# Stick-breaking score matmuls of mixer 0 split over both row halves of the PE array, using half-swapped copies of q and k made by SBUF-to-SBUF DMA

A Trainium2 kernel in raw Bass, reviewed for correctness before it was run.

## The reference

~~~python
import math
import jax, jax.numpy as jnp
from jax import lax
import numpy as np
D_MODEL = 1024
BATCH = 1
SEQ = 512
DEPTH = 2
CHUNK = 64
GLA_HEADS = 4
GLA_DK = 64
GLA_DV = 128
GLA_GATE_RANK = 16
GLA_TAU = 16.0
SB_HEADS = 8
SB_DIM = 64
SB_BLOCK = 128
C_HEADS = 16
C_KV_HEADS = 4
C_DIM = 64
SWA_WINDOW = 128
N_WIN_CHUNKS = SWA_WINDOW // CHUNK
T5_BUCKETS = 32
T5_MAX_DIST = 128
D_FF = 2816
CONV_WIDTH = 3
EPS = 1e-6
AB_SPLITS = [GLA_HEADS * GLA_DK, GLA_HEADS * GLA_DK, GLA_HEADS * GLA_DV,
             GLA_HEADS * GLA_DV, GLA_GATE_RANK,
             SB_HEADS * SB_DIM, SB_HEADS * SB_DIM, SB_HEADS * SB_DIM]
AB_IN = sum(AB_SPLITS)
AB_OUT_IN = GLA_HEADS * GLA_DV + SB_HEADS * SB_DIM
C_SPLITS = [C_HEADS * C_DIM, C_KV_HEADS * C_DIM, C_KV_HEADS * C_DIM]
C_IN = sum(C_SPLITS)
kernel_name = "hybrid_gla_stickbreak_swa_convffn"
def rms_norm(x, g):
    xf = x.astype(jnp.float32)
    y = xf * lax.rsqrt(jnp.mean(xf * xf, axis=-1, keepdims=True) + EPS)
    return (y * g.astype(jnp.float32)).astype(x.dtype)
def split_cols(t, sizes):
    return jnp.split(t, np.cumsum(sizes)[:-1].tolist(), axis=-1)
def gla_chunk_causal(q, k, v, log_a):
    B, T, H, K = q.shape
    V = v.shape[-1]
    n_chunks = T // CHUNK
    f = lambda t: t.astype(jnp.float32).reshape(B, n_chunks, CHUNK, H, t.shape[-1])
    q, k, v, log_a = f(q), f(k), f(v), f(log_a)
    cum = jnp.cumsum(log_a, axis=2)
    total = cum[:, :, -1]
    kv = jnp.einsum('bclhk,bclhv->bchkv', k * jnp.exp(total[:, :, None] - cum), v)
    def step(state, inp):
        decay, kv_c = inp
        state = decay[..., None] * state + kv_c
        return state, state
    _, states = lax.scan(step, jnp.zeros((B, H, K, V), jnp.float32),
                         (jnp.moveaxis(jnp.exp(total), 1, 0), jnp.moveaxis(kv, 1, 0)))
    states = jnp.moveaxis(states, 0, 1)
    o = jnp.einsum('bclhk,bchkv->bclhv', q, states)
    return o.reshape(B, T, H, V)
def stick_breaking(q, k, v):
    B, T, H, Dh = q.shape
    n_blocks = T // SB_BLOCK
    scale = Dh ** -0.5
    qb = q.reshape(B, n_blocks, SB_BLOCK, H, Dh).transpose(1, 0, 3, 2, 4)
    kpos = jnp.arange(T)
    def block(args):
        qi, i = args
        z = jnp.einsum('bhqd,bkhd->bhqk', qi, k).astype(jnp.float32) * scale
        qpos = i * SB_BLOCK + jnp.arange(SB_BLOCK)
        mask = kpos[None, :] < qpos[:, None]
        log_beta = jax.nn.log_sigmoid(z)
        log_1m = jnp.where(mask, jax.nn.log_sigmoid(-z), 0.0)
        suffix = lax.cumsum(log_1m, axis=3, reverse=True) - log_1m
        w = jnp.where(mask, jnp.exp(log_beta + suffix), 0.0)
        return jnp.einsum('bhqk,bkhd->bqhd', w.astype(v.dtype), v)
    out = lax.map(block, (qb, jnp.arange(n_blocks)))
    return out.transpose(1, 0, 2, 3, 4).reshape(B, T, H, Dh)
def t5_bucket(rel):
    nb = T5_BUCKETS // 2
    max_exact = nb // 2
    n = np.abs(rel)
    large = max_exact + (np.log(np.maximum(n, 1) / max_exact)
                         / math.log(T5_MAX_DIST / max_exact) * (nb - max_exact)).astype(np.int32)
    large = np.minimum(large, nb - 1)
    return (np.where(rel > 0, nb, 0) + np.where(n < max_exact, n, large)).astype(np.int32)
def band_keys(t, n_chunks):
    parts = []
    for off in range(N_WIN_CHUNKS - 1, -1, -1):
        parts.append(jnp.pad(t, ((0, 0), (off, 0), (0, 0), (0, 0), (0, 0)))[:, :n_chunks])
    return jnp.concatenate(parts, axis=2)
def swa_gqa_sinks(q, k, v, sinks, rel_bias):
    B, T, Hq, Dh = q.shape
    Hkv = k.shape[2]
    G = Hq // Hkv
    L = CHUNK
    W = N_WIN_CHUNKS * L
    n_chunks = T // L
    qc = q.reshape(B, n_chunks, L, Hkv, G, Dh)
    kw = band_keys(k.reshape(B, n_chunks, L, Hkv, Dh), n_chunks)
    vw = band_keys(v.reshape(B, n_chunks, L, Hkv, Dh), n_chunks)
    s = jnp.einsum('bcqhgd,bckhd->bchgqk', qc, kw).astype(jnp.float32) * (Dh ** -0.5)
    rel = np.arange(W)[None, :] - ((N_WIN_CHUNKS - 1) * L + np.arange(L)[:, None])
    bias = rel_bias.astype(jnp.float32)[t5_bucket(rel)]
    bias = bias.transpose(2, 0, 1).reshape(Hkv, G, L, W)
    offs = (N_WIN_CHUNKS - 1) - np.arange(W) // L
    valid = (np.arange(n_chunks)[:, None] - offs[None, :]) >= 0
    s = jnp.where(valid[None, :, None, None, None, :], s + bias, -1e30)
    sink = jnp.broadcast_to(sinks.astype(jnp.float32).reshape(1, 1, Hkv, G, 1, 1),
                            s.shape[:-1] + (1,))
    p = jax.nn.softmax(jnp.concatenate([s, sink], axis=-1), axis=-1)[..., :-1]
    o = jnp.einsum('bchgqk,bckhd->bcqhgd', p.astype(v.dtype), vw)
    return o.reshape(B, T, Hq, Dh)
def mixer_gla_sb(h, w_in, w_gate2, b_gate, gla_norm, w_out):
    B, T, _ = h.shape
    qa, ka, va, ra, ga, qb, kb, vb = split_cols(h @ w_in, AB_SPLITS)
    log_a = jax.nn.log_sigmoid((ga @ w_gate2 + b_gate).astype(jnp.float32)) / GLA_TAU
    hd = lambda t, n: t.reshape(B, T, n, -1)
    o_a = gla_chunk_causal(hd(qa, GLA_HEADS) * (GLA_DK ** -0.5), hd(ka, GLA_HEADS),
                           hd(va, GLA_HEADS), hd(log_a, GLA_HEADS))
    o_a = o_a * lax.rsqrt(jnp.mean(o_a * o_a, axis=-1, keepdims=True) + EPS)
    o_a = o_a.reshape(B, T, -1) * gla_norm.astype(jnp.float32)
    o_a = (o_a * jax.nn.silu(ra.astype(jnp.float32))).astype(h.dtype)
    o_b = stick_breaking(hd(qb, SB_HEADS), hd(kb, SB_HEADS), hd(vb, SB_HEADS))
    return jnp.concatenate([o_a, o_b.reshape(B, T, -1).astype(h.dtype)], axis=-1) @ w_out
def mixer_swa(h, w_qkv, sinks, w_out, rel_bias):
    B, T, _ = h.shape
    q, k, v = split_cols(h @ w_qkv, C_SPLITS)
    o = swa_gqa_sinks(q.reshape(B, T, C_HEADS, C_DIM), k.reshape(B, T, C_KV_HEADS, C_DIM),
                      v.reshape(B, T, C_KV_HEADS, C_DIM), sinks, rel_bias)
    return o.reshape(B, T, -1) @ w_out
def conv_ffn(h, w_up, conv_w, conv_b, w_down):
    T = h.shape[1]
    u = h @ w_up
    up = jnp.pad(u, ((0, 0), (CONV_WIDTH - 1, 0), (0, 0)))
    c = conv_b + sum(up[:, i:i + T] * conv_w[i] for i in range(CONV_WIDTH))
    g, val = jnp.split(c, 2, axis=-1)
    return (jax.nn.gelu(g) * val) @ w_down
def setup_inputs(seed: int = 0) -> dict:
    key = jax.random.key(seed)
    ks = jax.random.split(key, 20)
    n_even = (DEPTH + 1) // 2
    n_odd = DEPTH // 2
    f32 = jnp.float32
    def w(k, shape, fan_in):
        return jax.random.normal(k, shape, f32) * fan_in ** -0.5
    def gain(k, shape):
        return 1.0 + 0.05 * jax.random.normal(k, shape, f32)
    return {
        "x": jax.random.normal(ks[0], (BATCH, SEQ, D_MODEL), f32),
        "norm_mix": gain(ks[1], (DEPTH, D_MODEL)),
        "norm_ffn": gain(ks[2], (DEPTH, D_MODEL)),
        "norm_final": gain(ks[3], (D_MODEL,)),
        "ab_w_in": w(ks[4], (n_even, D_MODEL, AB_IN), D_MODEL),
        "ab_w_gate2": w(ks[5], (n_even, GLA_GATE_RANK, GLA_HEADS * GLA_DK), GLA_GATE_RANK),
        "ab_b_gate": 0.1 * jax.random.normal(ks[6], (n_even, GLA_HEADS * GLA_DK), f32),
        "ab_gla_norm": gain(ks[7], (n_even, GLA_HEADS * GLA_DV)),
        "ab_w_out": w(ks[8], (n_even, AB_OUT_IN, D_MODEL), AB_OUT_IN),
        "c_w_qkv": w(ks[9], (n_odd, D_MODEL, C_IN), D_MODEL),
        "c_sinks": 0.5 * jax.random.normal(ks[10], (n_odd, C_HEADS), f32),
        "c_w_out": w(ks[11], (n_odd, C_HEADS * C_DIM, D_MODEL), C_HEADS * C_DIM),
        "rel_bias": 0.5 * jax.random.normal(ks[12], (T5_BUCKETS, C_HEADS), f32),
        "ffn_w_up": w(ks[13], (DEPTH, D_MODEL, 2 * D_FF), D_MODEL),
        "ffn_conv_w": w(ks[14], (DEPTH, CONV_WIDTH, 2 * D_FF), CONV_WIDTH),
        "ffn_conv_b": 0.01 * jax.random.normal(ks[15], (DEPTH, 2 * D_FF), f32),
        "ffn_w_down": w(ks[16], (DEPTH, D_FF, D_MODEL), D_FF),
    }
def reference(x, norm_mix, norm_ffn, norm_final, ab_w_in, ab_w_gate2, ab_b_gate,
              ab_gla_norm, ab_w_out, c_w_qkv, c_sinks, c_w_out, rel_bias,
              ffn_w_up, ffn_conv_w, ffn_conv_b, ffn_w_down):
    for layer in range(DEPTH):
        i = layer // 2
        h = rms_norm(x, norm_mix[layer])
        if layer % 2 == 0:
            x = x + mixer_gla_sb(h, ab_w_in[i], ab_w_gate2[i], ab_b_gate[i],
                                 ab_gla_norm[i], ab_w_out[i])
        else:
            x = x + mixer_swa(h, c_w_qkv[i], c_sinks[i], c_w_out[i], rel_bias)
        h = rms_norm(x, norm_ffn[layer])
        x = x + conv_ffn(h, ffn_w_up[layer], ffn_conv_w[layer], ffn_conv_b[layer],
                         ffn_w_down[layer])
    return rms_norm(x, norm_final)
_drawn_inputs = setup_inputs
def setup_inputs(seed=0):
    import zlib
    import numpy as np
    out = dict(_drawn_inputs(seed))
    spreads = {}
    factors = {'ab_b_gate': 2.734, 'c_sinks': 8.0, 'ffn_conv_b': 5.589}
    for name, (base, spread) in spreads.items():
        noise = np.random.default_rng([zlib.crc32(name.encode()), seed]).standard_normal(out[name].shape)
        drawn = base * np.exp(spread * noise) if base else spread * noise
        out[name] = __import__('jax').numpy.asarray(drawn.astype(out[name].dtype))
    for name, factor in factors.items():
        out[name] = (out[name] * factor).astype(out[name].dtype)
    return out
~~~

## The kernel before

This version passed the check below.

Parts that the change does not touch are left out, as marked.

~~~python
from contextlib import ExitStack
import numpy as np
import concourse.bass as bass
from concourse import mybir
F32 = mybir.dt.float32
F32R = mybir.dt.float32r
BF16 = mybir.dt.bfloat16
ACT = mybir.ActivationFunctionType
ALU = mybir.AluOpType
AX = mybir.AxisListType
P = 128
T = 512
D = 1024
KC = D // P
TT = T // P
LAYERS = 2
CHUNK = 64
NCH = T // CHUNK
GH, GK, GV = 4, 64, 128
RANK = 16
TAU = 16.0
SH, SD = 8, 64
CH, CKV, CD = 16, 4, 64
DFF = 2816
FC = DFF // P
EPS = 1e-6
NEG = -1e30
RAW = 4
SPL = 2
UC = KC * P
# ... lines 31 to 33 left out
KG = GH * GK + RANK
# ... lines 35 to 37 left out
UP = 2 * FC
DRAIN = 3
DN = (6, 6, 5, 5)
DOFF = (0, 6, 12, 17)
# ... lines 42 to 48 left out
U_END = U_DN1 + 4 * KC
# ... lines 50 to 84 left out
def mix0_order():
    q, k = parts_of([0]), parts_of([1])
    fill = q[:4] + k[:4] + q[4:] + k[4:] + parts_of(range(2, N0))
    fill += out_parts(0, (4, 5, 6)) + out_parts(1, (4, 5, 6)) + out_parts(0, (7,)) + out_parts(1, (7,))
    return merged(fill + out_parts(0, range(4)) + out_parts(1, range(4)), EVENTS0)
EVENTS1 = ((2, "split", 2), (6, "ssq", 0), (10, "rinv", 0), (10, "split", 3), (21, "split", 4), (26, "s", 0),
           (26, "split", 5), (28, "s_exp", 0), (32, "s", 1), (33, "split", 6), (33, "split", 7), (36, "s_norm", 0),
           (45, "s_exp", 1), (50, "split", 8), (51, "s", 2), (51, "s_norm", 1), (53, "s_exp", 2), (53, "t", 0),
           (58, "s_norm", 2), (58, "split", 9), (61, "s", 3), (61, "t", 1), (68, "s", 4), (70, "s_exp", 3),
           (70, "t", 2), (70, "s_exp", 4), (70, "s_norm", 3), (71, "split", 10), (76, "s_norm", 4),
           (77, "split", 11), (78, "t", 3), (79, "split", 12), (80, "s", 5), (83, "t", 4), (83, "s_exp", 5),
           (88, "o", 0), (89, "o", 1), (92, "split", 13), (92, "o", 2), (92, "s_norm", 5), (93, "o", 3),
           (96, "o", 4), (96, "t", 5), (96, "s", 6), (97, "o", 5), (98, "s", 7), (104, "split", 14),
           (105, "s_norm", 6), (105, "s_exp", 6), (106, "s_norm", 7), (106, "s_exp", 7), (107, "t", 6),
           (109, "t", 7), (110, "o", 6), (111, "o", 7))
def mix1_order():
    fill = parts_of(range(N1))
    for c in range(3):
        fill += out_parts(c, range(6))
    return merged(fill + [step for c in range(3) for step in out_parts(c, (6, 7))], EVENTS1)
SEQ0, SEQ1 = mix0_order(), mix1_order()
SPL1 = 3
THIRD0, THIRD1 = 2, 3
U_TWO = 20
def slot(u):
    if u < U_TWO:
        return (0, 1, THIRD0)[u % 3]
    return (U_MIX1 % 2, (U_MIX1 + 1) % 2, THIRD1)[(u - U_MIX1) % 3] if U_MIX1 <= u < U_UP1 else u % SPL
def slot_free(u):
    last = [k for k in range(u) if slot(k) == slot(u)]
    return max(last[-1] + 1 if last else 0, U_UP0 if slot(u) == THIRD1 else 0)
S_GAIN = 0
S_GLA = S_GAIN + 5 * KC
S_CONV = S_GLA + GH
S_SINK = S_CONV + LAYERS * UP * 4
S_END = S_SINK + CH // 2
ZOFF = (0, 512, 1024, 896)
ZW = (512, 384, 256, 128)
ZN = 1280
def trunk(nc, xT, w_mix0, w_mix1, w_up, w_down, small, wg2, bias, out):
    ctx = ExitStack()
    with ctx:
        def sb(name, shape, dt=F32, where=ctx):
            return where.enter_context(nc.sbuf_tensor(name, shape, dt))
        def sem(name):
            return ctx.enter_context(nc.semaphore(name))
        par = sb("par", [P, S_END])
        rinv_col = sb("rinv_col", [P, TT])
        var_col = sb("var_col", [P, TT])
        mhalf = sb("mhalf", [P, TT])
        eps_col = sb("eps_col", [P, 1])
        gelu_warm = sb("gelu_warm", [P, 1])
        sb("filler", [P, 32])
        x = sb("x", [P, KC, T])
        h_hi = sb("h_hi", [P, KC, T], F32R)
        h_lo = sb("h_lo", [P, KC, T], F32R)
        w_raw = [sb(f"w_raw{r}", [P, UC]) for r in range(RAW)]
        w_hi = [sb(f"w_hi{s}", [P, UC], F32R) for s in range(SPL)]
        w_lo = [sb(f"w_lo{s}", [P, UC], F32R) for s in range(SPL)]
        rinv = sb("rinv", [P, T])
        ssq = sb("ssq", [P, T])
        sq = sb("sq", [P, T])
        ident = sb("ident", [P, P])
        ones = sb("ones", [P, P])
        diag = sq
        m0 = ExitStack()
        def s0(name, shape, dt=F32):
            return sb(name, shape, dt, m0)
        ident_bf = s0("ident_bf", [P, P], BF16)
        negmask = s0("negmask", [P, P], BF16)
        negtri = s0("negtri", [P, P], F32R)
        negones = s0("negones", [P, P], F32R)
        tri_f = s0("tri_f", [P, P])
        tri16 = s0("tri16", [P, P])
        early = ExitStack()
        w_hi.append(sb("w_hi_early", [P, UC], F32R, early))
        w_lo.append(sb("w_lo_early", [P, UC], F32R, early))
        early.close()
        raT = s0("raT", [P, GH, T])
        qbT = s0("qbT", [P, SH // 2, T])
        kbT = s0("kbT", [P, SH // 2, T])
        vb = s0("vb", [P, TT, SH * SD])
        va = s0("va", [P, TT, GH * GV])
        qaT = s0("qaT", [P, GH // 2, T])
        sbE = s0("sbE", [P, ZN])
        sbS = s0("sbS", [P, ZN])
        sbW = s0("sbW", [P, ZN])
# ... lines 172 to 184 left out
        st = [b[:, 0:2, :].rearrange("p a t -> p (a t)").rearrange("p (c v) -> p c v", c=NCH)
              for b in (qbT, kbT)]
        oF = va
        gq = [b[:, :].rearrange("p (a t) -> p a t", a=2) for b in (gE, gL)]
# ... lines 189 to 216 left out
        ps = ctx.enter_context(nc.psum_tensor("ps", [P, 8, T], F32))
        zs = ps[:, 4:7, :].rearrange("p b t -> p (b t)")
        B_O = 7
        B_RES = 4
        B_G = 2
        B_Z = 4
        g_banks = ps[:, B_G:B_G + 2, :].rearrange("p b t -> p (b t)")
        B_SSQ, B_RINV = 6, 7
        B_SC, B_T, B_PV = 2, 4, 6
        w_loaded = [sem(f"w_loaded{r}") for r in range(RAW)]
        w_hi_ready = sem("w_hi_ready")
        w_lo_ready = sem("w_lo_ready")
        unit_done = sem("unit_done")
        b_half = sem("b_half")
        x_loaded = [sem(f"x_loaded{i}") for i in range(4)]
        par_loaded = sem("par_loaded")
        wg2_loaded = sem("wg2_loaded")
        bias_loaded = sem("bias_loaded")
        consts = sem("consts")
        consts_dve = sem("consts_dve")
        sq_ready = sem("sq_ready")
        ssq_added = sem("ssq_added")
        hi_ready = sem("hi_ready")
        lo_ready = sem("lo_ready")
        x_updated = sem("x_updated")
        ssq_col = sem("ssq_col")
        var_ready = sem("var_ready")
        rcol_ready = sem("rcol_ready")
        diag_ready = sem("diag_ready")
        rbc_done = sem("rbc_done")
        rinv_ready = sem("rinv_ready")
        a_taken = sem("a_taken")
        b_taken = sem("b_taken")
        sb_z = sem("sb_z")
        sb_abs = sem("sb_abs")
        sb_e = sem("sb_e")
        sb_ln = sem("sb_ln")
        sb_sp = sem("sb_sp")
        sb_hi = sem("sb_hi")
        sb_lo = sem("sb_lo")
        sb_sum = sem("sb_sum")
        sb_w = sem("sb_w")
        sb_pv = sem("sb_pv")
        oc_hi_ready = sem("oc_hi_ready")
        oc_lo_ready = sem("oc_lo_ready")
        silu_done = sem("silu_done")
        g_t = sem("g_t")
        g_tcopy = sem("g_tcopy")
        g_z = sem("g_z")
        g_abs = sem("g_abs")
        g_e = sem("g_e")
        g_ln = sem("g_ln")
        g_log = sem("g_log")
        g_sum = sem("g_sum")
        g_total = sem("g_total")
# ... lines 272 to 319 left out
        B_PARTS = {"vb": 4, "va": 4, "kg": 3, "v": 2}
        B_COLS = {"vb": SH * SD, "va": GH * GV, "kg": KG, "v": CKV * CD}
        def a_before(units, u):
            return sum(n not in B_PARTS for n, _ in units[:u])
        def a_bank0(a):
# ... lines 325 to 337 left out
        def b_order(a):
            return (a % 2, 1 - a % 2, 2, 3)
        A_MIX0, B_MIX0 = a_before(MIX0, N0), b_before(MIX0, N0)
        N_CONSTS = 16
        WARM = 14
        NADD = KC + 1
        TH = T // 2
        def tok_half(half):
            return slice(half * TH, half * TH + TH)
        def last_w(t, k):
            return t[:, :, :].rearrange("p c t -> p (c t)")[:, DOFF[k] * P:(DOFF[k] + DN[k]) * P]
        B_LAST = (0, 1)
        B_RBC = (7, 4)
        SSQ_AT, RBC_AT, EARLY = 5, 14, 5
        def x_pair(i):
            return xT[:, 2 * i * T:(2 * i + 2) * T].rearrange("p (c t) -> p c t", t=T)
        def o1_psum(b):
            return ps[:, B_PV + b, :].rearrange("p (c e q) -> p e c q", e=2, q=CHUNK)
        def by_head(t):
            return t.rearrange("p (h c) -> p h c", h=2)
        def o1_half(t, g, b):
            return t[:, 2 * g:2 * g + 2, b * T // 2:(b + 1) * T // 2].rearrange("p e (c q) -> p e c q", q=CHUNK)
        block = ctx.enter_context(nc.Block())
        @block.sync
        def _(sp):
            def unit(u, r, src, cols=UC):
                sp.wait_ge(w_lo_ready, u - (RAW - 1))
                sp.dma_start(w_raw[r][:, 0:cols], src).then_inc(w_loaded[r], 16)
            def one(t, i):
                return t[bass.ds(i, 1)].rearrange("o p c -> (o p) c")
            for u in range(RAW):
                sp.dma_start(w_raw[u][:, :], w_mix0[u]).then_inc(w_loaded[u], 16)
                if u < 2:
                    i = 3 * u
                    sp.dma_start(x[:, 2 * i:2 * i + 2, :], x_pair(i)).then_inc(x_loaded[i], 16)
            sp.dma_start(wg2_sb[:, :], wg2).then_inc(wg2_loaded, 16)
            with sp.Fori(1, U_UP0 // RAW) as i:
                for k in range(RAW):
                    unit(RAW * i + k, k, one(w_mix0, RAW * i + k))
            for u in range(U_UP0 // RAW * RAW, U_UP0):
                unit(u, u % RAW, w_mix0[u])
            def ffn(layer, u_up, u_dn):
                with sp.Fori(0, UP // RAW) as i:
                    for k in range(RAW):
                        unit(u_up + k + RAW * i, (u_up + k) % RAW, one(w_up, layer * UP + k + RAW * i))
                with sp.Fori(0, KC) as i:
                    for k in range(len(DN)):
                        src = w_down[bass.ds(layer * KC + i, 1), :, DOFF[k] * P:(DOFF[k] + DN[k]) * P]
                        unit(u_dn + k + RAW * i, (u_dn + k) % RAW,
                             src.rearrange("o p c -> (o p) c"), DN[k] * P)
            ffn(0, U_UP0, U_DN0)
            with sp.Fori(0, (N1 + KC) // RAW) as i:
                for k in range(RAW):
                    unit(U_MIX1 + k + RAW * i, (U_MIX1 + k) % RAW, one(w_mix1, k + RAW * i))
            ffn(1, U_UP1, U_DN1)
            for half in range(2):
                for c in range(0, KC, 2):
                    sp.wait_ge(out_ready, KC * half + c + 2)
                    dst = out[:, c * T:(c + 2) * T].rearrange("p (c t) -> p c t", t=T)[:, :, tok_half(half)]
                    sp.dma_start(dst, x[:, c:c + 2, tok_half(half)]).then_inc(out_written, 16)
            sp.wait_ge(out_written, 16 * KC)
        @block.gpsimd
        def _(pool):
# ... lines 401 to 430 left out
            for half in range(2):
                cols = slice(2 * half, 2 * half + 2)
                pool.wait_ge(var_ready, 2 * LAYERS + half + 1)
                g.tensor_tensor(rinv_col[:, cols], var_col[:, cols], mhalf[:, cols], ALU.pow).then_inc(rcol_ready, 1)
        @block.scalar
        def _(act):
# ... lines 437 to 441 left out
            def hi_static(u):
                r, n = u % RAW, slot(u)
                act.wait_ge(w_loaded[r], 16 * (u // RAW) + 16)
                act.wait_ge(unit_done, slot_free(u))
                s.activation(w_hi[n][:, 0:UC], w_raw[r][:, :], ACT.Copy).then_inc(w_hi_ready, 1)
            def norm_tile(norm, c, r, last=False):
                act.wait_ge(x_updated, r + 1)
                act.wait_ge(ssq_added, norm * NADD + 1 + c)
                if not last:
                    s.activation(blk(h_hi, c), blk(x, c), ACT.Copy, scale=gain_at(norm, c)).then_inc(hi_ready, 1)
                s.activation(sq[:, :], blk(x, c), ACT.Square).then_inc(sq_ready, 1)
            def rinv_copy(norm):
                act.wait_ge(rbc_done, norm + 1)
# ... lines 455 to 458 left out
            for c in range(KC):
# ... lines 460 to 466 left out
                s.activation(h_hi[:, c, :], x[:, c, :], ACT.Copy, scale=gain_at(0, c)).then_inc(hi_ready, 1)
            def b_evac(dst, n_cols, src, tiles):
                for tt in tiles:
                    s.activation(dst[:, tt, :], src(tt, n_cols), ACT.Copy,
                                 scale=rinv_col[:, tt:tt + 1]).then_inc(b_taken, 1)
            for name, i, span in SEQ0:
                if name == "unit":
                    n, part = MIX0[i]
                    if n in B_PARTS and part == B_PARTS[n] - 1:
                        dst, order = {"vb": vb, "va": va, "kg": kg}[n], b_order(a_before(MIX0, i))
                        if span[0] < 4 <= span[1]:
                            act.wait_ge(b_half, b_before(MIX0, i + 1) // TT)
                            b_evac(dst, B_COLS[n], b_tile, order[0:2])
                        if span[1] == 8:
# ... lines 481 to 489 left out
                elif name == "z":
                    act.wait_ge(sb_z, i + 1)
                    act.wait_ge(sb_sp, i)
                    s.activation(sbE[:, :], zs[:, 0:ZN], ACT.Abs).then_inc(sb_abs, 1)
                elif name == "z_exp":
                    act.wait_ge(sb_abs, i + 1)
# ... lines 496 to 499 left out
                elif name == "sfx":
                    act.wait_ge(sb_sum, i + 1)
                    act.wait_ge(sb_pv, i // 2)
                    s.activation((sbS if i % 2 else sbW)[:, :], zs[:, 0:ZN], ACT.Exp).then_inc(sb_w, 1)
                elif name == "pv":
                    act.wait_ge(sb_pv, i + 1)
# ... lines 506 to 529 left out
                elif name == "silu":
                    act.wait_ge(a_taken, a_before(MIX0, MIX0.index(("ra", 2 * i + 1))) + 1)
                    s.activation(raT[:, 2 * i:2 * i + 2, :], raT[:, 2 * i:2 * i + 2, :], ACT.Silu).then_inc(silu_done, 1)
                elif name == "gout":
# ... lines 534 to 541 left out
            def ffn(layer, norm, u_up, u_dn, r0, next_cols, last):
# ... lines 543 to 546 left out
                def mid(i, k):
                    m, pair = layer * UP + k + 4 * i, layer * FC + k // 2 + 2 * i
                    taps = S_CONV + (layer * UP + k) * 4 + 16 * i
                    if k >= 4 or not isinstance(i, int) or pair >= 2:
                        act.wait_ge(ylo_ready if k % 2 else y_mul, pair - 1)
                    act.wait_ge(u_scaled, m + 1)
                    s.activation(cv[k % 4][:, :], us[k % 2][:, 2:2 + T], ACT.Identity,
# ... lines 554 to 591 left out
                def last_hi(k):
                    u = u_dn + 4 * (KC - 1) + k
                    act.wait_ge(w_loaded[u % RAW], 16 * (u // RAW) + 16)
                    act.wait_ge(unit_done, u_dn)
                    s.activation(last_w(h_hi, k), w_raw[u % RAW][:, 0:DN[k] * P], ACT.Copy).then_inc(w_hi_ready, 1)
                def last_squares():
                    for half in range(2):
                        act.wait_ge(x_updated, r0 + KC + half)
                        act.wait_ge(ssq_added, (norm + 1) * NADD + KC)
                        s.activation(sq[:, tok_half(half)], x[:, KC - 1, tok_half(half)],
                                     ACT.Square).then_inc(sq_ready, 1)
# ... lines 603 to 654 left out
            w_out(3, U_OUT1, 2 * KC, SPL1)
            ffn(1, 3, U_UP1, U_DN1, 3 * KC, None, True)
        @block.vector
        def _(dve):
# ... lines 659 to 663 left out
            def lo_static(u):
                dve.wait_ge(w_hi_ready, u + 1)
                v.tensor_tensor(w_lo[slot(u)][:, 0:UC], w_raw[u % RAW][:, :], w_hi[slot(u)][:, 0:UC].bitcast(F32),
                                ALU.subtract).then_inc(w_lo_ready, 1)
            def add_sq(norm, c, squares=sq[:, :]):
                dve.wait_ge(sq_ready, norm * KC + 1 + c)
                dve.wait_ge(ssq_added, norm * NADD + 1 + c)
                v.tensor_tensor(ssq[:, :], ssq[:, :], squares, ALU.add).then_inc(ssq_added, 1)
            def h_lo_part(norm, c):
                dve.wait_ge(hi_ready, norm * KC + 1 + c)
                v.scalar_tensor_tensor(blk(h_lo, c), blk(x, c), gain_at(norm, c),
                                       blk(h_hi, c).bitcast(F32), ALU.mult, ALU.subtract).then_inc(lo_ready, 1)
            def res_add(c, bank, units):
                dve.wait_ge(unit_done, units)
                v.tensor_tensor(blk(x, c), ps[:, bank, :], blk(x, c), ALU.add).then_inc(x_updated, 1)
            def res_split(norm, c, r, last=False):
                if not last:
                    dve.wait_ge(x_updated, r + 1)
                    h_lo_part(norm, c)
                add_sq(norm, c)
            def rms(norm):
                dve.wait_ge(ssq_col, norm + 1)
                v.tensor_scalar(var_col[:, :], ps[:, B_SSQ, 0:TT], 1.0 / D, EPS, ALU.mult, ALU.add).then_inc(var_ready, 1)
                if norm < 2 * LAYERS:
                    v.memset(ssq[:, :], 0.0).then_inc(ssq_added, 1)
                dve.wait_ge(rcol_ready, norm + 1)
                v.tensor_tensor(diag[:, :].rearrange("p (a t) -> p a t", a=TT),
                                ident[:, :].unsqueeze(1).broadcast_to([P, TT, P]),
                                rinv_col[:, :].unsqueeze(2).broadcast_to([P, TT, P]), ALU.mult).then_inc(diag_ready, 1)
            v.memset(ssq[:, :], 0.0).then_inc(ssq_added, 1)
            for c in range(KC):
                if c % 4 == 0:
                    lo_static(c // 4)
                h_lo_part(0, c)
            dve.wait_ge(consts, N_CONSTS)
            v.tensor_copy(ident_bf[:, :], ident[:, :]).then_inc(consts_dve, 1)
            v.tensor_copy(negtri[:, :], tri_f[:, :]).then_inc(consts_dve, 1)
            v.tensor_scalar(negones[:, :], ones[:, :], -1.0, None, ALU.mult).then_inc(consts_dve, 1)
            def a_evac0(u):
                (n, i), a = MIX0[u], a_before(MIX0, u)
                dve.wait_ge(unit_done, u + 1)
                src = ps[:, a_bank0(a), :]
                if n in ("ra", "kb"):
                    dst = (raT if n == "ra" else kbT)[:, i, :]
                    ins = v.tensor_tensor(dst, src, rinv[:, :], ALU.mult)
                else:
                    dst, width = (qbT, SD) if n == "qb" else (qaT, GK)
                    ins = v.scalar_tensor_tensor(dst[:, i, :], src, width ** -0.5, rinv[:, :], ALU.mult, ALU.mult)
                ins.then_inc(a_taken, 1)
            for name, i, span in SEQ0:
                if name == "unit" and span[1] == 8:
                    if i >= 2 and MIX0[i][0] not in B_PARTS:
                        a_evac0(i)
                elif name == "split":
                    lo_static(i)
                elif name == "sq":
                    for c in range(4 * i, 4 * i + 4):
                        add_sq(0, c, sq0[c])
                elif name == "ssq":
                    rms(0)
                elif name == "rinv":
                    dve.wait_ge(rinv_ready, 1)
                    a_evac0(0)
                    a_evac0(1)
                elif name == "z_soft":
                    dve.wait_ge(sb_ln, i + 1)
                    dve.wait_ge(sb_pv, i // 2)
                    v.scalar_tensor_tensor(sbS[:, :], zs[:, 0:ZN], 0.0, sbE[:, :], ALU.max, ALU.add).then_inc(sb_sp, 1)
                    dve.wait_ge(sb_sp, i + 1)
                    v.tensor_copy(sbH[:, :], sbS[:, :]).then_inc(sb_hi, 1)
                    dve.wait_ge(sb_hi, i + 1)
                    v.tensor_tensor(sbL[:, :], sbS[:, :], sbH[:, :].bitcast(F32), ALU.subtract).then_inc(sb_lo, 1)
                elif name == "pv":
                    dve.wait_ge(oc_hi_ready, i + 1)
                    v.tensor_tensor(oc_lo[:, GH + i, :], ps[:, B_O, :],
                                    oc_hi[:, GH + i, :].bitcast(F32), ALU.subtract).then_inc(oc_lo_ready, 1)
                elif name == "gz":
                    dve.wait_ge(g_t, 1)
                    v.tensor_copy(gaT[0:RANK, :], ps[0:RANK, B_G, :]).then_inc(g_tcopy, 1)
                elif name == "gz_v":
                    dve.wait_ge(g_ln, 1)
                    v.scalar_tensor_tensor(gL[:, :], g_banks, 0.0, gE[:, :], ALU.min, ALU.subtract).then_inc(g_log, 1)
                elif name == "gd_v":
                    dve.wait_ge(g_exp, 1)
                    keys = kg[:, :, 0:GH * GK]
                    v.tensor_tensor(keys, gE[:, :].rearrange("p (a n) -> p a n", a=TT), keys, ALU.mult).then_inc(g_kd, 1)
                elif name == "gkv_v":
                    dve.wait_ge(g_kv, i + 1)
                    dve.wait_ge(g_exp, 2)
                    for c in range(NCH):
                        kv = ps[:, B_G + c % 2, (c // 2) * GV:(c // 2 + 1) * GV]
                        if c == 0:
                            v.tensor_copy(st[i][:, 0, :], kv).then_inc(g_state, 1)
                        else:
                            dve.wait_ge(g_state, NCH * i + c)
                            v.scalar_tensor_tensor(st[i][:, c, :], st[i][:, c - 1, :], dec[:, i, c:c + 1], kv,
# ... lines 760 to 872 left out
            def a_evac1(i):
# ... lines 874 to 878 left out
                else:
                    src, scale = (t.rearrange("p (c q) -> p c q", q=CHUNK) for t in (src, scale))
                    ins = v.scalar_tensor_tensor(q1[:, part // 2, :, part % 2, :], src, CD ** -0.5, scale,
                                                 ALU.mult, ALU.mult)
                ins.then_inc(a_taken, 1)
            for name, i, span in SEQ1:
                if name == "unit" and span[1] == 8:
# ... lines 886 to 899 left out
                elif name == "s":
# ... lines 901 to 912 left out
                    if half == 0:
                        v.memset(sc[:, :, :].rearrange("p (h c) k -> p h c k", h=2)[:, :, 0, 0:CHUNK],
                                 NEG).then_inc(c_mask, 1)
                        dve.wait_ge(c_mask, g + 1)
                    v.tensor_reduce(mx[:, :], sc[:, :, :], AX.X, ALU.max).then_inc(c_mx, 1)
                    dve.wait_ge(c_mx, i + 1)
                    dve.wait_ge(c_sink, 1)
# ... lines 920 to 938 left out
            def last_scale(half, c0, c1):
                dve.wait_ge(rbc_done, 2 * LAYERS + half + 1)
                for c in range(c0, c1):
                    v.scalar_tensor_tensor(x[:, c, tok_half(half)], x[:, c, tok_half(half)], gain_at(2 * LAYERS, c),
                                           ps[:, B_RBC[half], 0:TH], ALU.mult, ALU.mult).then_inc(out_ready, 1)
            for half in range(2):
# ... lines 945 to 948 left out
                if half == 1:
                    last_scale(0, EARLY, EARLY + 1)
                dve.wait_ge(sq_ready, KC * (2 * LAYERS + 1) + half)
                dve.wait_ge(ssq_added, NADD * 2 * LAYERS + KC)
                v.tensor_tensor(ssq[:, toks], ssq[:, toks], sq[:, toks], ALU.add).then_inc(ssq_added, 1)
                dve.wait_ge(ssq_col, 2 * LAYERS + half + 1)
                v.tensor_scalar(var_col[:, cols], ps[:, B_SSQ, cols], 1.0 / D, EPS, ALU.mult, ALU.add).then_inc(var_ready, 1)
                if half == 1:
                    last_scale(0, EARLY + 1, KC)
                dve.wait_ge(rcol_ready, 2 * LAYERS + half + 1)
                v.tensor_tensor(diag[:, toks].rearrange("p (a t) -> p a t", a=2),
                                ident[:, :].unsqueeze(1).broadcast_to([P, 2, P]),
# ... lines 961 to 963 left out
        def _(pe):
            mm = nc.tensor.matmul
            def three(dst, w, m, first, last, shared=False):
                mm(dst, w[0], m[0], start=first, stop=False, skip_group_check=shared)
                mm(dst, w[0], m[1], start=False, stop=False, skip_group_check=shared)
# ... lines 969 to 981 left out
            def b_unit(u, part, parts, tile, n_cols, span=(0, 8), a_taken_by=None):
# ... lines 983 to 987 left out
                for step in range(span[0] * steps // 8, span[1] * steps // 8):
# ... lines 989 to 991 left out
                    if a_taken_by is not None and c == 0 and tt == 1:
                        pe.wait_ge(a_taken, a_taken_by)
                    tok = slice(tt * P, (tt + 1) * P)
                    ins = three(tile(tt, n_cols), (h_hi[:, c, tok], h_lo[:, c, tok]), w_blocks(slot(u), k, n_cols),
# ... lines 996 to 1000 left out
            def ssq_mm(norm):
                if norm == 0:
                    pe.wait_ge(consts, N_CONSTS)
                pe.wait_ge(ssq_added, NADD * (norm + 1))
                for tt in range(TT):
                    ins = mm(ps[:, B_SSQ, tt:tt + 1], ssq[:, tt * P:(tt + 1) * P], ones[:, 0:1],
                             start=True, stop=True)
                ins.then_inc(ssq_col, 1)
            def rinv_mm(norm):
                pe.wait_ge(diag_ready, norm + 1)
                mm(ps[:, B_RINV, :], ones[:, :], diag[:, :], start=True, stop=True).then_inc(rbc_done, 1)
            def out_blocks(units, u0, c, blocks, first, last, o_hi, o_lo, ready):
                if first:
# ... lines 1014 to 1061 left out
            def down_tail(u_dn, r0):
                pe.wait_ge(x_updated, r0 + KC - 3)
                for k in range(4):
# ... lines 1065 to 1070 left out
                    ins.then_inc(unit_done, 1)
                pe.wait_ge(u_scaled, LAYERS * UP)
                for half in range(2):
                    toks = tok_half(half)
# ... lines 1075 to 1089 left out
            def last_sum(half):
                pe.wait_ge(ssq_added, NADD * 2 * LAYERS + KC + half + 1)
                for tt in (2 * half, 2 * half + 1):
                    ins = mm(ps[:, B_SSQ, tt:tt + 1], ssq[:, tt * P:(tt + 1) * P], ones[:, 0:1], start=True, stop=True)
                ins.then_inc(ssq_col, 1)
            def last_rbc(half):
                pe.wait_ge(diag_ready, 2 * LAYERS + half + 1)
                mm(ps[:, B_RBC[half], 0:TH], ones[:, :], diag[:, tok_half(half)],
                   start=True, stop=True).then_inc(rbc_done, 1)
            pe.wait_ge(consts, 3)
            for _ in range(WARM):
                mm(ps[:, B_RINV, 0:P], ones[:, :], ones[:, :], start=True, stop=True)
            for at, (name, i, span) in enumerate(SEQ0):
                if name == "unit":
                    n, part = MIX0[i]
                    a, b_done = a_before(MIX0, i), b_before(MIX0, i)
                    if n in B_PARTS:
                        if part == 0 and span[0] == 0:
                            if b_done:
                                pe.wait_ge(b_taken, b_done)
                            if n == "va":
                                pe.wait_ge(g_exp, 2)
                        b_unit(i, part, B_PARTS[n], b_tile, B_COLS[n], span,
                               a if a > 2 else None)
                    else:
                        if a >= 4 and span[0] == 0:
                            pe.wait_ge(a_taken, a - 1)
                        if b_done and span[0] == 0:
                            after_group = MIX0[i - 1][0] in B_PARTS
                            pe.wait_ge(b_taken, b_done - TT + 1 if after_group else b_done)
                        a_unit(i, slot(i), a_bank0(a), 0 if i < 2 else None, span)
                elif name == "ssq":
                    ssq_mm(0)
                elif name == "rinv":
                    rinv_mm(0)
                elif name == "z":
                    j, rows = i // 2, slice(SD * (i % 2), SD * (i % 2) + SD)
                    pe.wait_ge(a_taken, a_before(MIX0, MIX0.index(("kb", j))) + 1)
                    pe.wait_ge(consts_dve, 3)
                    pe.wait_ge(sb_w, i)
                    for b in (0, 1, 3, 2):
                        mm(zs[:, ZOFF[b]:ZOFF[b] + ZW[b]], kbT[rows, j, b * P:(b + 1) * P],
                           qbT[rows, j, b * P:T], start=b != 3, stop=False, skip_group_check=True)
                    for b in range(TT):
                        ins = mm(zs[:, ZOFF[b]:ZOFF[b] + P], ident_bf[:, :], negmask[:, :],
                                 start=False, stop=False, skip_group_check=True)
                    ins.then_inc(sb_z, 1)
                elif name == "sfx":
                    pe.wait_ge(sb_lo, i + 1)
                    for b in range(TT):
                        for c in range(b, TT):
                            lhs = negtri if c == b else negones
                            dst = zs[:, ZOFF[b] + (c - b) * P:ZOFF[b] + ZW[b]]
                            for part in (sbH, sbL):
                                ins = mm(dst, lhs[:, :], part[:, ZOFF[c]:ZOFF[c] + ZW[c]],
                                         start=False, stop=c == TT - 1 and part is sbL, skip_group_check=True)
                    ins.then_inc(sb_sum, 1)
                elif name == "pv":
                    pe.wait_ge(sb_w, 2 * i + 2)
                    pe.wait_ge(oc_lo_ready, i)
                    for b in range(TT):
                        for hh, w in enumerate((sbW, sbS)):
                            h = 2 * i + hh
                            ins = mm(ps[SD * hh:SD * hh + SD, B_O, b * P:T], vb[:, b, h * SD:(h + 1) * SD],
                                     w[:, ZOFF[b]:ZOFF[b] + ZW[b]], start=b == 0, stop=b == TT - 1)
                    ins.then_inc(sb_pv, 1)
                elif name == "gt":
                    pe.wait_ge(b_taken, b_before(MIX0, MIX0.index(("kg", 2)) + 1))
                    for tt in range(TT):
                        ins = nc.tensor.transpose(ps[0:RANK, B_G, tt * P:(tt + 1) * P], kg[:, tt, GH * GK:KG],
                                                  ident[:, :])
                    ins.then_inc(g_t, 1)
                elif name == "gz":
                    pe.wait_ge(wg2_loaded, 16)
                    pe.wait_ge(g_tcopy, 1)
                    for tt in range(TT):
                        ins = mm(ps[:, B_G + tt // 2, (tt % 2) * 256:(tt % 2) * 256 + GH * GK],
                                 gaT[:, tt * P:(tt + 1) * P], wg2_sb[:, :], start=True, stop=True)
                    ins.then_inc(g_z, 1)
                elif name == "gs":
# ... lines 1170 to 1194 left out
                elif name == "go":
                    pe.wait_ge(a_taken, a_before(MIX0, MIX0.index(("qa", 1))) + 1)
                    pe.wait_ge(g_state, 2 * NCH)
                    if i:
# ... lines 1199 to 1213 left out
                elif name == "out":
                    if is_first(SEQ0, at):
                        pe.wait_ge(a_taken, A_MIX0 - 1 + i)
                    def ready(k):
                        pe.wait_ge(*((gla_lo_ready, k + 1) if k < GH else (oc_lo_ready, k - GH + 1)))
                    out_blocks(MIX0, U_OUT0, i, span, is_first(SEQ0, at), is_last(SEQ0, at), oc_hi, oc_lo, ready)
            out_tiles(MIX0, U_OUT0, 0, oc_hi, oc_lo)
            ffn(0, 1, U_UP0, U_DN0, KC, False)
            for at, (name, i, span) in enumerate(SEQ1):
                if name == "unit":
# ... lines 1224 to 1227 left out
                    else:
                        if a >= 4 and span[0] == 0:
                            pe.wait_ge(a_taken, A_MIX0 + a - 1)
                        a_unit(U_MIX1 + i, slot(U_MIX1 + i), a_bank1(a), 2 * KC if i == 0 else None, span)
                elif name == "ssq":
# ... lines 1233 to 1235 left out
                elif name == "s":
                    g, half = i // 2, i % 2
                    for unit in (("k", g // 2), ("q", 2 * g + 1)):
                        pe.wait_ge(a_taken, A_MIX0 + a_before(MIX1, MIX1.index(unit)) + 1)
                    pe.wait_ge(c_pad, 1)
                    pe.wait_ge(c_bias, i)
# ... lines 1242 to 1248 left out
                elif name == "t":
                    if i == 0:
                        pe.wait_ge(a_taken, A_MIX0 + 4)
                    pe.wait_ge(c_p, i + 1)
                    pe.wait_ge(c_tc, i)
# ... lines 1254 to 1274 left out
                elif name == "out":
                    if is_first(SEQ1, at):
                        if i < 2:
                            pe.wait_ge(a_taken, A_MIX0 + a_before(MIX1, N1) - 1 + i)
                        else:
                            pe.wait_ge(c_bias, CH // 2)
# ... lines 1281 to 1305 left out
def kernel(x, norm_mix, norm_ffn, norm_final, ab_w_in, ab_w_gate2, ab_b_gate, ab_gla_norm, ab_w_out,
# ... lines 1307 to 1345 left out
    aps = {n: nc.dram_tensor(n, a.shape, F32, kind="ExternalInput").ap() for n, a in arrays.items()}
    out = nc.dram_tensor("out", (P, KC * T), F32, kind="ExternalOutput").ap()
# ... lines 1348 to 1353 left out
~~~

## The change

Each stick-breaking head contracts over only 64 rows, so its four score matmuls leave half of the PE array idle. The sync queue now copies each q/k head pair into `sq` and `ssq` with the two partition halves exchanged, so key blocks 1 and 2 can run on the opposite half while blocks 0 and 3 stay on the head's own half, 640 columns on each side. `sq` and `ssq` are borrowed while no norm uses them, and the clear of `ssq` for the next norm moves behind the last head. The mixer-0 weight loads are unrolled so that each swap can be inserted at a chosen unit.

~~~diff
--- before.py
+++ after.py
@@ -102,8 +102,13 @@
     for c in range(3):
         fill += out_parts(c, range(6))
     return merged(fill + [step for c in range(3) for step in out_parts(c, (6, 7))], EVENTS1)
 SEQ0, SEQ1 = mix0_order(), mix1_order()
+def swap_before(j):
+    steps = [(name, i) for name, i, _ in SEQ0]
+    before = steps[:steps.index(("z", 2 * j - 1))] if j else []
+    running = max([i for name, i in before if name == "unit"], default=0)
+    return max(running, MIX0.index(("kb", j))) + RAW + 1
 SPL1 = 3
 THIRD0, THIRD1 = 2, 3
 U_TWO = 20
 def slot(u):
@@ -146,8 +151,10 @@
         sq = sb("sq", [P, T])
         ident = sb("ident", [P, P])
         ones = sb("ones", [P, P])
         diag = sq
+        q_swap, k_swap = sq, ssq
+        FIRST_SWAPPED = 1
         m0 = ExitStack()
         def s0(name, shape, dt=F32):
             return sb(name, shape, dt, m0)
         ident_bf = s0("ident_bf", [P, P], BF16)
@@ -246,8 +253,9 @@
         rbc_done = sem("rbc_done")
         rinv_ready = sem("rinv_ready")
         a_taken = sem("a_taken")
         b_taken = sem("b_taken")
+        sb_swapped = sem("sb_swapped")
         sb_z = sem("sb_z")
         sb_abs = sem("sb_abs")
         sb_e = sem("sb_e")
         sb_ln = sem("sb_ln")
@@ -370,12 +378,20 @@
                 if u < 2:
                     i = 3 * u
                     sp.dma_start(x[:, 2 * i:2 * i + 2, :], x_pair(i)).then_inc(x_loaded[i], 16)
             sp.dma_start(wg2_sb[:, :], wg2).then_inc(wg2_loaded, 16)
-            with sp.Fori(1, U_UP0 // RAW) as i:
-                for k in range(RAW):
-                    unit(RAW * i + k, k, one(w_mix0, RAW * i + k))
-            for u in range(U_UP0 // RAW * RAW, U_UP0):
+            def swap_halves(j):
+                sp.wait_ge(a_taken, a_before(MIX0, MIX0.index(("kb", j))) + 1)
+                if j:
+                    sp.wait_ge(sb_z, 2 * j)
+                for dst, t in ((q_swap, qbT), (k_swap, kbT)):
+                    for half in range(2):
+                        sp.dma_start(dst[SD * (1 - half):SD * (2 - half), :],
+                                     t[SD * half:SD * half + SD, j, :]).then_inc(sb_swapped, 16)
+            for u in range(RAW, U_UP0):
+                for j in range(SH // 2):
+                    if u == swap_before(j):
+                        swap_halves(j)
                 unit(u, u % RAW, w_mix0[u])
             def ffn(layer, u_up, u_dn):
                 with sp.Fori(0, UP // RAW) as i:
                     for k in range(RAW):
@@ -683,9 +699,9 @@
                 add_sq(norm, c)
             def rms(norm):
                 dve.wait_ge(ssq_col, norm + 1)
                 v.tensor_scalar(var_col[:, :], ps[:, B_SSQ, 0:TT], 1.0 / D, EPS, ALU.mult, ALU.add).then_inc(var_ready, 1)
-                if norm < 2 * LAYERS:
+                if 0 < norm < 2 * LAYERS:
                     v.memset(ssq[:, :], 0.0).then_inc(ssq_added, 1)
                 dve.wait_ge(rcol_ready, norm + 1)
                 v.tensor_tensor(diag[:, :].rearrange("p (a t) -> p a t", a=TT),
                                 ident[:, :].unsqueeze(1).broadcast_to([P, TT, P]),
@@ -732,8 +748,10 @@
                     dve.wait_ge(sb_sp, i + 1)
                     v.tensor_copy(sbH[:, :], sbS[:, :]).then_inc(sb_hi, 1)
                     dve.wait_ge(sb_hi, i + 1)
                     v.tensor_tensor(sbL[:, :], sbS[:, :], sbH[:, :].bitcast(F32), ALU.subtract).then_inc(sb_lo, 1)
+                    if i == SH - 1:
+                        v.memset(ssq[:, :], 0.0).then_inc(ssq_added, 1)
                 elif name == "pv":
                     dve.wait_ge(oc_hi_ready, i + 1)
                     v.tensor_tensor(oc_lo[:, GH + i, :], ps[:, B_O, :],
                                     oc_hi[:, GH + i, :].bitcast(F32), ALU.subtract).then_inc(oc_lo_ready, 1)
@@ -1126,11 +1144,17 @@
                     j, rows = i // 2, slice(SD * (i % 2), SD * (i % 2) + SD)
                     pe.wait_ge(a_taken, a_before(MIX0, MIX0.index(("kb", j))) + 1)
                     pe.wait_ge(consts_dve, 3)
                     pe.wait_ge(sb_w, i)
-                    for b in (0, 1, 3, 2):
-                        mm(zs[:, ZOFF[b]:ZOFF[b] + ZW[b]], kbT[rows, j, b * P:(b + 1) * P],
-                           qbT[rows, j, b * P:T], start=b != 3, stop=False, skip_group_check=True)
+                    if i >= FIRST_SWAPPED:
+                        pe.wait_ge(sb_swapped, 64 * (j + 1))
+                    other = slice(SD * (1 - i % 2), SD * (2 - i % 2))
+                    for b in (0, 1, 2, 3):
+                        kT, qT = kbT[rows, j, :], qbT[rows, j, :]
+                        if i >= FIRST_SWAPPED and b in (1, 2):
+                            kT, qT = k_swap[other, :], q_swap[other, :]
+                        mm(zs[:, ZOFF[b]:ZOFF[b] + ZW[b]], kT[:, b * P:(b + 1) * P], qT[:, b * P:T],
+                           start=b != 3, stop=False, skip_group_check=True)
                     for b in range(TT):
                         ins = mm(zs[:, ZOFF[b]:ZOFF[b] + P], ident_bf[:, :], negmask[:, :],
                                  start=False, stop=False, skip_group_check=True)
                     ins.then_inc(sb_z, 1)
~~~

## The check

The check is the build for the chip, then a run in the instruction-level simulator with its race detector on. The run must end, and the outputs must be finite and agree with the reference within bounds. The ways it can end:

A. it passes
B. a data race: two accesses to the same memory (SBUF, PSUM or DRAM) that nothing orders, a PSUM bank conflict among them
C. a semaphore race: a wait that different increments can meet, or an increment or clear that is not ordered with a wait and can change what the wait sees
D. deadlock or hang: instructions wait on each other for ever, whether the build finds the cycle, the simulator stops, or the run times out
E. NaN or inf turns up in an output or on the way
F. wrong values: finite, but they differ from the reference by more than the check allows
G. a read of memory that was never written or still holds another tile's data, or an access out of bounds
H. the build refuses the kernel: no space, an operand or instruction that the hardware rules do not allow, or a check of the builder such as low-precision accumulation
I. the chip stops the program with an error

## The review, before the run

**Deadlock on the sync queue.** This is the largest risk, because SP now blocks in `swap_halves` before later weight loads.
- `swap_before(j)` is M + 5, where M is the larger of the last unit started before z(2j-1) and the index of kb j. Units up to M + 4 are therefore already issued.
- Load M + 4 waits for `w_lo_ready` ≥ M + 1, which is splits 0..M. These precede z(2j).
- With three weight slots, a split that z(2j-1) depends on can be at most about unit M + 3, which is loaded.
- The maximum in `swap_before` is taken over "unit" steps only. There are 14 A units and 11 B units, so M ≤ 24 and every swap falls at u ≤ 29. With eight output units `U_UP0` is 33, so no swap is skipped. The lowest is u = 6, above `RAW`.

**Swap 0 deserves the least trust.** kb 0 is unit 1, but it is evacuated at the "rinv" event (`a_evac0(1)`), not when the unit ends. The formula uses only the index, giving u = 6. If split 6 came before "rinv" in the vector or scalar stream, unit 6 would wait for `a_taken` 2, and that would wait for unit 6. Split 6 reuses the slot of unit 3, which ends near step 32 if units have eight steps. The first z needs rinv, so rinv is likely earlier. `EVENTS0` is not shown, so this is not closed by a line.

**`q_swap` = `sq` = `diag`.**
- Before the first DMA, `rinv_mm(0)` reads `diag` and raises `rbc_done`. ACT copies and raises `rinv_ready`, and DVE waits for that before the evacuations that raise `a_taken`. SP waits for `a_taken`.
- Afterwards, ACT's Square in `norm_tile(1, 0)` waits for `ssq_added` ≥ 10, which is the moved memset.

**`k_swap` = `ssq`.**
- `ssq_mm(0)` reads it and raises `ssq_col`, which DVE waits for in `rms(0)` before any evacuation.
- The memset follows z_soft 7. That step waited for `sb_ln` 8, which descends from `sb_abs` and `sb_z` 8, so the last matmul has read the copy.
- The count is unchanged: memset 1, adds to 9, memset 10. `0 < norm` removes the old memset, so there is no double increment. Output tile 0 needs pv 3 and hence z_soft 7, so moving the clear makes no cycle.

**Reuse between pairs.** Swap j waits for `sb_z` ≥ 2j, so heads 2j-2 and 2j-1 have read the old copy. Each swap adds 4 × 16 = 64, and PE waits for `64 * (j + 1)`. Swap j+1 cannot start before PE has passed that wait, so no partial count can satisfy it.

**Sources.** SP waits for the same `a_taken` value that PE already used for z. `st` later overlays blocks 0:2 of `qbT` and `kbT`. Those blocks were already protected until z(3), and z(2) waits for swap 1, so the DMA reads are covered too.

**Addressing.** Half 1 goes to rows 0:64 and half 0 to rows 64:128, so `swap[other]` equals `t[rows]`. Both operands of each matmul start at the same partition. All are fp32, and no cast is asked of the DMA. The unrolled loads cover the same units as the loop plus remainder.

**PSUM.**
- Blocks 0, 1, 2, 3 land in banks 4, 5, 6, 5. Block 1 clears bank 5 before block 3 writes its disjoint columns with `start=False`, so block 3 still overwrites.
- The Trainium skill's PSUM page says matmuls on different row tiles must not write one bank at once, and blocks 1 and 3 are such a pair. Block 2 stands between them on block 1's rows, and block 3 queues behind the 512 columns of block 0 against 384 for block 1. They should not overlap, and they are in order on one engine.
- The identity matmuls use all rows and follow in order.

**Open point.** Some mixer-0 code is not shown. A scratch use of `sq` or `ssq` there would race. Visible GLA scratch is `gE`, `gL` and `gq`.

**Numerics.** The same products are summed over the same 64 rows.

Chances: A 77%, B 8%, C 2%, D 7%, E 1%, F 2%, G 1%, H 1%, I 1%.

Forecast: A

## The result

The version failed with a data race.

~~~text
PsumBankConflict: PSUM bank conflict (core 0): PE WRITE(ps) and the earlier PE WRITE(ps) both use PSUM bank 5, partitions 0-31, and nothing orders them: the earlier instruction is PE instruction #208 and engine PE is only synchronized with PE instructions through #194. PSUM collision: two Tensor Engine matmuls from different row tiles (stationary operands at SBUF partitions 0 and 64, tiling mode 64x128) write the same PSUM bank quadrant (partitions 0-127 and 0-127) without ordering. The PE array runs different row tiles of one tiling mode concurrently; on trn2 this is NRT error 1004 (PSUM_COLLISION) at 4 or more fp32 columns per matmul and silently wrong sums at 1-2 columns. Order the two with a semaphore wait, or put them on different banks. (neuron-cc's scheduler fences such pairs, in a pass concourse does not run; Tile serializes the accesses to each PSUM bank.)
Prior Instruction I-3266 :  PE Matmult out=[dt.float32@ps_set+2560:[[4096, 128], [1, 384]]] in=[dt.float32@sq_set+128:[[512, 64], [1, 384]], dt.float32@ssq_set+128:[[512, 64], [1, 128]]] start_tensor_calc=True stop_tensor_calc=False tile_size=(64, 128) tile_position=(0, 0) 
Current Instruction I-3268 :  PE Matmult out=[dt.float32@ps_set+2944:[[4096, 128], [1, 128]]] in=[dt.float32@qbT_set+131456:[[2048, 64], [1, 128]], dt.float32@kbT_set+131456:[[2048, 64], [1, 128]]] start_tensor_calc=False stop_tensor_calc=False tile_size=(64, 128) tile_position=(64, 0) 
~~~

## The repair

A later version passed the same check. Against the failing version:

~~~diff
--- before.py
+++ after.py
@@ -1142,21 +1142,21 @@
                     rinv_mm(0)
                 elif name == "z":
                     j, rows = i // 2, slice(SD * (i % 2), SD * (i % 2) + SD)
                     pe.wait_ge(a_taken, a_before(MIX0, MIX0.index(("kb", j))) + 1)
                     pe.wait_ge(consts_dve, 3)
                     pe.wait_ge(sb_w, i)
                     if i >= FIRST_SWAPPED:
                         pe.wait_ge(sb_swapped, 64 * (j + 1))
                     other = slice(SD * (1 - i % 2), SD * (2 - i % 2))
-                    for b in (0, 1, 2, 3):
+                    for b in (0, 1, 3, 2):
                         kT, qT = kbT[rows, j, :], qbT[rows, j, :]
-                        if i >= FIRST_SWAPPED and b in (1, 2):
+                        if i >= FIRST_SWAPPED and b in (1, 3):
                             kT, qT = k_swap[other, :], q_swap[other, :]
                         mm(zs[:, ZOFF[b]:ZOFF[b] + ZW[b]], kT[:, b * P:(b + 1) * P], qT[:, b * P:T],
                            start=b != 3, stop=False, skip_group_check=True)
                     for b in range(TT):
                         ins = mm(zs[:, ZOFF[b]:ZOFF[b] + P], ident_bf[:, :], negmask[:, :],
                                  start=False, stop=False, skip_group_check=True)
                     ins.then_inc(sb_z, 1)
                 elif name == "sfx":
                     pe.wait_ge(sb_lo, i + 1)
~~~

## Why

**The fault.** Of these two lines of the score step, the second puts the two blocks of PSUM bank 5 on different row halves of the PE array, with no wait between them:

`for b in (0, 1, 2, 3):`
`if i >= FIRST_SWAPPED and b in (1, 2):`

`ZOFF = (0, 512, 1024, 896)` and `ZW = (512, 384, 256, 128)` place the blocks, and `zs` begins at bank 4 with 512 columns per bank. Block 0 fills bank 4. Block 1 takes columns 0 to 383 of bank 5 and block 3 takes columns 384 to 511 of the same bank. Block 2 lies in bank 6. With `b in (1, 2)`, block 1 reads the swapped copy on the `other` rows while block 3 stays on `rows`.

**The message, counted out.** The earlier output is `ps_set+2560`, which is 5 × 512, with 384 columns: block 1. Its operands are `sq_set+128` and `ssq_set+128` at tile position (0, 0). The later output is `ps_set+2944`, which is 2560 + 384, with 128 columns: block 3, at tile position (64, 0).

The later operand offset 131456 is 64 × 2048 + 384. That is row 64, `j` = 0, column 3 × 128. The own rows are therefore 64 to 127 and `j` is 0, so this is head `i` = 1, the first head with `i >= FIRST_SWAPPED`. Every later head makes the same pair, with the halves exchanged for even `i`.

All waits of the step (`a_taken`, `consts_dve`, `sb_w`, `sb_swapped`) stand before the loop, and none stands between the four matmuls. This agrees with the tool's statement that PE is "only synchronized with PE instructions through #194", while block 1 is #208. The tool counts two row tiles of one tiling mode as concurrent, so program order does not order their writes. Their columns are disjoint, but the conflict is by bank and quadrant.

Before the change, all four blocks of a head used the same `rows`, so both score blocks of bank 5 came from one row tile.

**The repair.** `b in (1, 3)` is the edit that removes the pair. Blocks 1 and 3 now both run on the `other` rows, and blocks 0 and 2 both run on the head's own rows. Within a head, each bank receives its score blocks from one row tile, so the concurrency within a bank is gone and the check is not merely silenced. The price is balance: 768 columns on one half and 512 on the other, in place of 640 and 640.

The order `(0, 1, 3, 2)` restores the order from before the change. Block 1 preceded block 3 in both orders, so the `start=b != 3` scheme is the same either way. Whether `b in (1, 3)` with the order `(0, 1, 2, 3)` would pass was not run. The tool's own two suggestions, a semaphore wait between blocks 1 and 3 or different banks for them, were not run either.

The half-swapping DMAs, the `sb_swapped` counts, the moved clear of `ssq` and the unrolled weight loads are not the cause of this failure. The repair leaves them alone, and that version passed.

**Not settled.** The report shows a missing order, not an overlap in time. How block 1 and block 3 would fall in time with block 2 between them is not shown.

## On a chip

Yes, if the two matmuls overlap: the Trainium skill's PSUM page reports that two TensorE writes from different row tiles of one tiling mode into one bank and quadrant raise error 1004 at 4 or more fp32 columns per matmul, and block 3 has 128. Nothing shown says whether block 2 and the queue would in fact keep these two apart on a chip, and the page says the hardware does not arbitrate, so software has to order them.

## The review in hindsight

The review found the exact pair and the exact rule, then argued it away and forecast A with 8% on B. The step that went wrong is: "Block 2 stands between them on block 1's rows, and block 3 queues behind the 512 columns of block 0 against 384 for block 1. They should not overlap, and they are in order on one engine."

Two things were assumed there. One is that an estimate of streaming time can stand in for an order. The other is that issue order on PE orders writes from different row tiles, although the rule the review had just cited exists only for matmuls that all run on PE.

The code needed one more question: which wait lies between block 1 and block 3? All the `pe.wait_ge` lines stand above the `for b` loop, so the answer is none. With 512 + 384 = 896 as block 3's offset, both blocks are in bank 5, and `b in (1, 2)` separates their rows. That was enough to forecast B.

The doubt over swap 0 and the unseen `EVENTS0`, named as the place of least trust, did not come true: the repaired version keeps those lines and passed. The checks of `sq`, `ssq` and the semaphore counts are likewise consistent with that pass.

## What to carry to other kernels

When matmuls are moved to other row tiles of the PE array, list for each PSUM bank and quadrant which row tiles write it with no wait on the earlier write's completion and no explicit drain between them. Two row tiles of one tiling mode in such a list are a conflict to the check, even with disjoint columns and all instructions on one engine. What passed here was the same row half for all score blocks of a head that share a bank. Where the halves differ, look for a wait from which the earlier matmul's completion follows, or an explicit drain, since a wait on something unrelated orders nothing. An estimate of how long the instructions stream is not an order.
